# A change to a kernel

A Trainium2 kernel in raw Bass. Each change is traced through the code before it is run; then its result is given, and at the end why.

## The inputs

From the reference program:

~~~python
D_MODEL = 1024
BATCH = 1
SEQ = 512
DEPTH = 1
D_MIX = D_MODEL
ATT_WIDTH = D_MIX // 2
POOL_WIDTH = D_MIX - ATT_WIDTH
HEAD_DIM = 64
N_HEADS = ATT_WIDTH // HEAD_DIM
IDX_HEADS = 4
IDX_DIM = 64
IDX_ROPE_DIM = 32
INDEX_TOPK = 256
POOL_WINDOWS = (2, 4, 8, 16)
N_POOL_GROUPS = len(POOL_WINDOWS)
POOL_CH = POOL_WIDTH // N_POOL_GROUPS
D_FF = 2816
ROPE_THETA = 10000.0
NORM_EPS = 1e-6
Q_BLOCK = 128
IN_SPLITS = (ATT_WIDTH, ATT_WIDTH, ATT_WIDTH, IDX_HEADS * IDX_DIM, IDX_DIM, IDX_HEADS, POOL_WIDTH)
IN_COLS = sum(IN_SPLITS)
GRID_W = 64
CTX_LEN = 256
A_HEADS = 8
A_KV_HEADS = 2
A_GROUPS = A_HEADS // A_KV_HEADS
B_HEADS = 8
B_KV_HEADS = 2
B_GROUPS = B_HEADS // B_KV_HEADS
WINDOW = 128
BLOCK = 128
CONV_WIDTH = 3
LN_EPS = 1e-5
QK_EPS = 1e-6
N_MOD = 6
DEEPNORM_ALPHA = (2.0 * DEPTH) ** 0.25
DEEPNORM_BETA = (8.0 * DEPTH) ** -0.25
OFF_QA = 0
OFF_KA = OFF_QA + A_HEADS * HEAD_DIM
OFF_VA = OFF_KA + A_KV_HEADS * HEAD_DIM
OFF_QB = OFF_VA + A_KV_HEADS * HEAD_DIM
def setup_inputs(seed=0):
    out = dict(first_inputs(seed))
    for name, value in second_inputs(seed + 1).items():
        if name != "x":
            out[name + "_2"] = value
    return out
def setup_inputs(seed=0):
    import zlib
    import numpy as np
    out = dict(_drawn_inputs(seed))
    spreads = {}
    factors = {'ffn1_norm': 4.541,
     'mix_norm': 3.858,
     'q_norm': 8.0,
     'k_norm': 8.0,
     'ffn2_norm': 7.579,
     'ctx_2': 8.0,
     'c_ctx_2': 4.854,
     'b_mod_2': 6.121,
     'b_in_2': 8.0,
     'attn_sink_2': 8.0,
     'q_norm_g_2': 8.0,
     'k_norm_g_2': 8.0,
     'w_branch_a_2': 2.715,
     'w_branch_b_2': 3.194,
     'ln1_b_2': 2.873,
     'conv_b_2': 8.0,
     'ln2_b_2': 2.851}
    for name, (base, spread) in spreads.items():
        noise = np.random.default_rng([zlib.crc32(name.encode()), seed]).standard_normal(out[name].shape)
        drawn = base * np.exp(spread * noise) if base else spread * noise
        out[name] = jnp.asarray(drawn.astype(out[name].dtype))
    for name, factor in factors.items():
        out[name] = (out[name] * factor).astype(out[name].dtype)
    return out
~~~

## The kernel

This version passes the check below. Parts that the changes do not touch are left out, as marked.

~~~python
from contextlib import ExitStack
import numpy as np
import concourse.bass as bass
from concourse import mybir
F32 = mybir.dt.float32
F32R = mybir.dt.float32r
I32 = mybir.dt.int32
ALU = mybir.AluOpType
ACT = mybir.ActivationFunctionType
AX_X = mybir.AxisListType.X
P = 128
D = 1024
S = 512
KT = D // P
# ... lines 15 to 17 left out
CTX = 256
CT = CTX // P
HS = S // 2
DH = 64
NH = 8
ATT = NH * DH
NKV = 2
# ... lines 25 to 39 left out
SLOTS = 4
SLAB = 8 * P
# ... lines 42 to 62 left out
    before = np.where(col >= row, np.float32(0), neg)
    after = np.where(col <= row, np.float32(0), neg)
# ... lines 65 to 80 left out
        put("sin" + name, sin)
    return out
class Chain:
    def __init__(self, engine, sem):
        self.engine, self.sem, self.n, self.links = engine, sem, 0, 0
    def link(self, instruction):
        instruction.then_inc(self.sem, 1)
        self.n, self.links = self.n + 1, self.links + 1
        self.engine.wait_ge(self.sem, self.n)
    def loop(self, first, end, per, body):
        if first >= end:
            return
        start, links = self.n, self.links
        if end - first == 1:
            body(first)
        else:
            with self.engine.Fori(first, end) as i:
                self.n = start + (i - first) * per
                body(i)
        assert self.links - links == per, (self.links - links, per)
        self.n = start + (end - first) * per
def loop(engine, first, end, body):
    if end - first == 1:
        body(first)
    elif end > first:
        with engine.Fori(first, end) as i:
            body(i)
def build(nc, t):
    stack = ExitStack()
    with stack:
        _build(nc, t, stack)
def _build(nc, t, stack):
    stages = []
    def stage(name, slabs, width, sources):
        base = sum(s["slabs"] for s in stages)
        dmas = len(sources(0, 0))
        raw = sum(s["slabs"] // SLOTS * s["dmas"] for s in stages)
        stages.append(dict(name=name, slabs=slabs, width=width, sources=sources, base=base,
                           dmas=dmas, raw=raw, its=slabs // SLOTS))
    def kview(w):
        return w.rearrange("(k p) n -> p k n", p=P)
    def ffn(name, gate, up, up_off, down):
        for n, (f0, nf) in enumerate(PARTS_OF[name]):
            stage(f"{name}_up{n}", 2 * nf, SLAB, lambda i, j, f0=f0: [
                (0, kview(gate if j % 2 == 0 else up)[:, :, bass.ds(
                    (i * 2 + (f0 + j // 2)) * P + (up_off if j % 2 else 0), P)])])
            stage(f"{name}_down{n}", KT, nf * P, lambda i, j, f0=f0, nf=nf: [
                (0, kview(down[f0 * P:(f0 + nf) * P, :])[:, :, bass.ds((i * 4 + j) * P, P)])])
    def columns(name, w, first, n):
        stage(name, n, SLAB, lambda i, j: [(0, kview(w)[:, :, bass.ds((i * 4 + j) * P + first, P)])])
    def rows(name, w, first, width, per):
        stage(name, KT // per, per * width, lambda i, j: [
# ... lines 133 to 140 stand in the diff
    rows("q", w_in, 0, ATT, 2)
    rows("v", w_in, 2 * ATT, ATT, 2)
    columns("out1", t["w_out"][0], 0, KT)
    ffn("f2", t["ffn2_w_gate"][0], t["ffn2_w_up"][0], 0, t["ffn2_w_down"][0])
    for g in range(3):
        rows(f"proj{g}", w_in2, 512 * g, 512, 2)
    columns("gates", w_in2, 1536, 16)
    wa, wb = t["w_branch_a_2"][0], t["w_branch_b_2"][0]
    lower, upper = slice(0, DH), slice(DH, P)
    def paired_heads(w, half):
        return w.rearrange("(v k p) n -> v p k n", v=2, p=DH)[half]
    stage("merge", KT, SLAB, lambda i, j: [
        (c, paired_heads(w, half)[:, :, bass.ds((i * 4 + j) * P, P)], rows)
        for c, w in ((0, wa), (4, wb)) for half, rows in enumerate((lower, upper))])
    columns("out2", t["w_out_2"][0], 0, KT)
    ffn("f3", t["w_up_2"][0], t["w_up_2"][0], FF, t["w_down_2"][0])
    stage_of = {s["name"]: s for s in stages}
    nxt = {a["name"]: b for a, b in zip(stages, stages[1:])}
    by_act = {"idx", "pool", "q", "k", "v", "gates"}
    drain_base, totals = {}, {"v": KT, "a": 0}
    for s in stages:
        who = "a" if s["name"] in by_act else "v"
        drain_base[s["name"]] = totals[who]
        totals[who] += s["slabs"]
    def sb(name, cols, dt=F32):
        return stack.enter_context(nc.sbuf_tensor(name, [P, cols], dt))
    first_byte = {}
    def region(name, cols):
        first_byte[name] = (nc.sbuf_base, cols * 4)
        return stack.enter_context(nc.sbuf_tensor(name + "_room", [P, cols], F32))
    def at(name, where, cols, dt=F32):
        room, first = where
        base, size = first_byte[room]
        assert (first + cols) * 4 <= size, (name, room)
        return nc.alloc_sbuf_tensor_at(name, [P, cols], dt, offset=base + first * 4)
    x = sb("x", KT * S)
    region("act", 2 * KT * S)
    region("hid", 2 * KT * S)
    region("free", 8320)
    region("kv", 4608)
    region("stats", 3 * S)
    actH = at("actH", ("act", 0), KT * S, F32R)
    actL = at("actL", ("act", KT * S), KT * S, F32R)
    hidH = at("hidH", ("hid", 0), KT * S, F32R)
    hidL = at("hidL", ("hid", KT * S), KT * S, F32R)
    region("raw", SLOTS * SLAB)
    raw = at("raw", ("raw", 0), SLOTS * SLAB)
    region("high", SLOTS * SLAB)
    wH = at("wH", ("high", 0), SLOTS * SLAB, F32R)
    region("low", SLOTS * SLAB)
    wL = at("wL", ("low", 0), SLOTS * SLAB, F32R)
    region("const", N_CONST)
# ... lines 193 to 209 left out
    biasx = at("biasx", ("rope", 4 * ST * DH), 512)
# ... lines 211 to 215 left out
    vA = at("vA", ("kv", 3072), (CT + ST) * NKV * DH)
    vB = at("vB", ("kv", 3840), (CT + ST) * NKV * DH)
# ... lines 218 to 231 left out
        g, first, _ = VEC[name]
# ... lines 233 to 243 left out
    ctx_nat = at("ctx_nat", ("kv", 0), CT * D)
# ... lines 245 to 263 left out
    prob2A = [at(f"prob2A{n}", (("high", "low")[n // 4], 2 * SLAB + n % 4 * S), S) for n in range(8)]
# ... lines 265 to 272 left out
    qB0 = at("qB0", ("raw", 3 * SLAB), NH * P, F32R)
    qA1 = at("qA1", ("raw", 2 * SLAB), NH * P, F32R)
# ... lines 275 to 300 left out
    ps = stack.enter_context(nc.psum_tensor("ps", [P, 8, 512], F32))
# ... lines 302 to 310 left out
    raw_in = [sem(f"raw_in{j}") for j in range(SLOTS)]
# ... lines 312 to 315 left out
    slab_done = sem("slab_done")
    drained_v, drained_a = sem("drained_v"), sem("drained_a")
    v_step, a_step, p_step = sem("v_step"), sem("a_step"), sem("p_step")
# ... lines 319 to 368 left out
    def units1():
        for tile in range(ST):
            for head in range(NH):
                w = P * (tile + 1)
                half = (slice(0, DH), slice(DH, P))[head % 2]
                yield dict(W=w, bank=head % 4,
                           product=(qT1[half, (tile % 2 * 4 + head // 2) * P:][:, 0:P],
# ... lines 376 to 383 left out
    def key_blocks(T):
        near = [b for b in range(T + 1, T + 4) if CT <= b < CT + ST]
        return list(range(CT + ST)) if wide(T) else near + list(range(CT))
    def mask_block(T, s):
        b = key_blocks(T)[s]
        return None if wide(T) or b not in (T + 1, T + 3) or b < CT else (T + 1, T + 3).index(b)
    STEPS2 = [(T, s) for T in range(TILES2) for s in range(len(key_blocks(T)))]
    STEP_OF = {ts: i for i, ts in enumerate(STEPS2)}
# ... lines 392 to 452 left out
    SILU_BEFORE = {f"f{a}_up{n}": NF * (a - 1) + f0 for a in (1, 2) for n, (f0, _) in enumerate(PARTS)}
# ... lines 454 to 482 left out
        ring, first = (prob2B, STEP_OF[ST, 0]) if wide(T) else (prob2A, 0)
# ... lines 484 to 506 left out
    def bank(b, w=512, first=0):
        return ps[:, b, first:first + w]
# ... lines 509 to 527 left out
    def rotate(E, link, v, tmp, heads, groups, half, cos, sin, last=None):
# ... lines 529 to 558 left out
    def _(sp):
# ... lines 560 to 567 left out
        def slab(st, i, j, first=False):
# ... lines 569 to 576 left out
            for c, src, *rows in st["sources"](i, j):
                k, n = src.shape[1], src.shape[2]
                dst = raw[rows[0] if rows else slice(0, P), j * SLAB + c * P:j * SLAB + c * P + k * n].rearrange(
                    "p (k n) -> p k n", k=k)
                sp.dma_start(dst, src).then_inc(raw_in[j], 16)
        def slabs(st, first, end):
            def body(i):
                for j in range(SLOTS):
# ... lines 585 to 590 left out
        for st in stages:
            begun = 0
            if st["name"] == "f1_up0":
                for j in range(1, SLOTS):
# ... lines 595 to 601 left out
            if st["name"] == "q":
                sp.wait_ge(mod_cols, 7)
                sp.wait_ge(slab_done, stage_of["idx"]["base"])
# ... lines 605 to 609 left out
            if st["name"] == "f3_up1":
                sp.wait_ge(slab_done, stage_of["f3_up0"]["base"])
# ... lines 612 to 621 left out
    def _(pool):
# ... lines 623 to 627 left out
        for g, w in enumerate(POOL_WINDOWS):
            nc.gpsimd.memset(inv_w[:, g:g + 1], 1.0 / w).then_inc(cleared, 1)
        def lows(st, i, then=None, slots=range(SLOTS), halves=(0, 1)):
            for j in slots:
                a, w = j * SLAB, st["width"]
                for n, b in [(n, a + n * (w // 2)) for n in halves]:
                    pool.wait_ge(hi_ready, i * 8 + ((st["base"] + j) * 2 + n + 1))
                    nc.gpsimd.tensor_tensor(wL[:, b:b + w // 2], raw[:, b:b + w // 2], wH[:, b:b + w // 2].bitcast(F32),
# ... lines 636 to 639 left out
        link = chain.link
# ... lines 641 to 702 left out
        for st in stages:
# ... lines 704 to 722 left out
            else:
# ... lines 724 to 730 left out
                if st["name"] == "idx":
                    pool.wait_ge(slab_done, stage_of["ctxkv"]["base"])
# ... lines 733 to 778 left out
    def _(pe):
        def product(out, a, b, first, last):
            return nc.tensor.matmul(out, a, b, start=first, stop=last)
        def split_product(out, wh, wl, xh, xl, first, last):
            product(out, wh, xh, first, False)
            product(out, wh, xl, False, False)
            return product(out, wl, xh, False, last)
        def row_sums(n):
            pe.wait_ge(acc_done, ACC_TOTAL[n])
            for q in range(ST):
                mm = product(ps[:, 4, q:q + 1], acc[:, q * P:(q + 1) * P], ones[:, 0:1], True, True)
            mm.then_inc(row_sum, 1)
        def spread_rows(n, b=5):
            pe.wait_ge(rn_ready, n + 1)
            for q in range(ST):
                mm = product(bank(b, P, q * P), rn[:, q:q + 1].broadcast_to([P, P]), ident, True, True)
            mm.then_inc(row_bcast, 1)
        def feature_tiles(name, opH, opL, ready, K=KT, drained=drained_v, after=None, late=None, peel=0, during=None, tail=None,
                          first=None, paired=False):
            st = stage_of[name]
            def body(i, js=range(SLOTS)):
                for j in js:
                    pe.wait_ge(drained, i * 4 + (drain_base[name] + j - 3))
                    for k in range(K):
# ... lines 803 to 806 left out
                        a = j * SLAB + k * P
                        mm = split_product(bank(j), wH[:, a:a + P], wL[:, a:a + P],
# ... lines 809 to 813 left out
                    mm.then_inc(slab_done, 1)
# ... lines 815 to 820 left out
            for i in range(peel):
                if i == 0 and first:
                    first()
                elif i == 0 and paired:
                    slab_pair(name, ready, K, after=after)
                    body(0, range(2, SLOTS))
# ... lines 827 to 831 left out
        def slab_pair(name, ready, K, after=None):
            st, d0 = stage_of[name], drain_base[name]
            for ks in (range(K - 1), (K - 1,)):
                for j in range(2):
                    for k in ks:
# ... lines 837 to 841 left out
                        a = j * SLAB + k * P
                        mm = split_product(bank(j), wH[:, a:a + P], wL[:, a:a + P],
                                           hidH[:, k * S:(k + 1) * S], hidL[:, k * S:(k + 1) * S], k == 0, k == K - 1)
                        if k == K - 1:
                            mm.then_inc(slab_done, 1)
                            if after:
                                after(0, j)
        def token_tiles(name, width, bank0, before, after=None, tiles=None, inside=None, bank_free=None):
            st = stage_of[name]
            before()
            for j in range(SLOTS):
                for kk in range(2):
                    k, a = 2 * j + kk, j * SLAB + kk * width
                    pe.wait_ge(lo_ready, (st["base"] + j) * 2 + kk + 1)
                    if tiles is not None:
                        pe.wait_ge(act_ready, tiles + k + 1)
                    for q in range(ST):
                        if bank_free and k == 0:
                            pe.wait_ge(bank_free[0], bank_free[1] + q + 1)
                        xh, xl = (b[:, k * S + q * P:k * S + (q + 1) * P] for b in (actH, actL))
                        o = bank(bank0 + q, width)
                        product(o, xh, wH[:, a:a + width], k == 0, False)
                        product(o, xl, wH[:, a:a + width], False, False)
                        mm = product(o, xh, wL[:, a:a + width], False, k == KT - 1)
                        if name == "v" and k == KT - 1 and q < ST - 1:
                            mm.then_inc(v_block, 1)
                    if inside and kk == 0:
                        inside(j)
                mm.then_inc(slab_done, 1)
# ... lines 871 to 901 left out
        def first_slabs():
            pe.wait_ge(hi_ready, 1)
            for k in range(4):
                a, xh, xl = k * P, tile(actH, k), tile(actL, k)
                pe.wait_ge(act_hi, k + 1)
                product(bank(0), wH[:, a:a + P], xh, k == 0, False)
                pe.wait_ge(act_ready, k + 1)
                product(bank(0), wH[:, a:a + P], xl, False, False)
            second_x_half()
            pe.wait_ge(lo_ready, 1)
            for k in range(4):
                product(bank(0), wL[:, k * P:(k + 1) * P], tile(actH, k), False, False)
            pe.wait_ge(lo_ready, 2)
            for k in range(4, KT):
                pe.wait_ge(act_ready, k + 1)
                mm = split_product(bank(0), wH[:, k * P:(k + 1) * P], wL[:, k * P:(k + 1) * P],
                                   tile(actH, k), tile(actL, k), False, k == KT - 1)
            mm.then_inc(slab_done, 1)
            for j in range(1, SLOTS):
                pe.wait_ge(drained_v, 4 + [X_BANK[m] for m in X_LAST].index(j) + 1)
                for k in range(KT):
                    if k in (0, KT // 2):
                        pe.wait_ge(lo_ready, j * 2 + (1 if k == 0 else 2))
                    a = j * SLAB + k * P
                    mm = split_product(bank(j), wH[:, a:a + P], wL[:, a:a + P],
# ... lines 927 to 929 left out
                mm.then_inc(slab_done, 1)
# ... lines 931 to 940 left out
        def token_halves(name, ready, K, seen, early, hook):
            st, d0 = stage_of[name], drain_base[name]
            slab_pair(name, ready, K)
            for j in range(2, SLOTS):
                pe.wait_ge(lo_ready, (st["base"] + j + 1) * 2)
                pe.wait_ge(drained_v, d0 + j - 3)
                for k in range(K):
                    a = j * SLAB + k * P
                    mm = split_product(bank(j), wH[:, a:a + P], wL[:, a:a + P],
                                       hidH[:, k * S:(k + 1) * S], hidL[:, k * S:(k + 1) * S], k == 0, k == K - 1)
                    early(j, k)
                mm.then_inc(slab_done, 1)
            for half in range(2):
                for j in range(SLOTS):
# ... lines 955 to 959 left out
                    for k in range(K):
                        a = j * SLAB + k * P
                        mm = split_product(bank(j, HS, half * HS), wH[:, a:a + P], wL[:, a:a + P],
                                           half_of(hidH, k, half), half_of(hidL, k, half), k == 0, k == K - 1)
                        if k == K - 1:
                            mm.then_inc(slab_done if half else half_done, 1)
# ... lines 966 to 989 left out
        def third_slabs():
            st, d0 = stage_of["f3_up0"], drain_base["f3_up0"]
            for half in range(2):
                for js in ((0, 1, 2), (3,)):
                    for k in range(KT):
                        for j in js:
# ... lines 996 to 1002 left out
                            a = j * SLAB + k * P
                            mm = split_product(bank(j, HS, half * HS), wH[:, a:a + P], wL[:, a:a + P],
                                               half_of(actH, k, half), half_of(actL, k, half), k == 0, k == KT - 1)
                            if half == 1 and k == KT - 1:
                                mm.then_inc(slab_done, 1)
# ... lines 1008 to 1016 left out
        def up_down(name, hid0, first_hook, during=None):
            for n, (f0, nf) in enumerate(PARTS_OF[name]):
                hooked = ctx_sums("f1_up1") if (name, n) == ("f1", 1) else first_hook if n == 0 else None
                sums = mod_hook(name, n) if (name, n) in MOD_FIRST else None
                if name == "f1" and n == 2:
                    context_turn()
                ready = (act_low, KT - DVE_LOWS) if name == "f3" else (act_ready, ACT_BEFORE[name])
                feature_tiles(f"{name}_up{n}", actH, actL, ready, after=hooked,
                              peel={("f2", 1): 2, ("f1", 1): 4}.get((name, n), 1 if n == 0 or sums else 0), late=sums,
                              first={("f1", 0): first_slabs, ("f3", 0): third_slabs}.get((name, n)))
                if (name, n) == ("f3", 2):
                    last_down((hid_ready, hid0 + f0), nf)
                    continue
                if name == "f1" and n < 2:
                    feature_tiles(f"f1_down{n}", hidH, hidL, (hid_ready, hid0 + f0), K=nf,
                                  after=ctx_sums(f"f1_down{n}"), peel=2, paired=True)
                    continue
                feature_tiles(f"{name}_down{n}", hidH, hidL, (hid_ready, hid0 + f0), K=nf,
                              after=(lambda i, j, nf=nf, sums=sums: (i, j) == (0, 1) and sums(nf // 2 - 1)) if sums else None,
                              during=during if n == 2 else None, peel=1, paired=True)
        def norm_hook(n):
            def after(i, j):
                if (i, j) == (0, 0):
                    row_sums(n)
                if (i, j) == (0, 1):
                    spread_rows(n)
            return after
        def mod_sums(i, ctx_too):
            pe.wait_ge(mod_half, (i + 1) * 2)
            if not isinstance(i, int) or i > 0:
                pe.wait_ge(mod_cols, i)
            for q in range(8 if ctx_too else 4):
                mm = nc.tensor.transpose(bank(6 + q // 4, P, q % 4 * P), mod_acc[:, q * P:(q + 1) * P], ident)
            mm.then_inc(mod_sum, 1)
        def context_turn():
            pe.wait_ge(ctx_in, 16)
            pe.wait_ge(mod_cols, 4)
            pe.wait_ge(stat_out, 1)
            pe.wait_ge(cols_ready, 1)
            for k in range(KT):
                for q in range(CT):
                    mm = nc.tensor.transpose(bank(4 + k // 2, P, (k % 2) * CTX + q * P),
                                             ctx_nat[:, q * D + k * P:q * D + (k + 1) * P], ident)
            mm.then_inc(ctx_T, 1)
        def mod_hook(name, n):
            def sums(i):
                if (name, n) == ("f1", 2) and isinstance(i, int) and i == 0:
                    pe.wait_ge(ctx_drained, KT)
                if (name, n) == ("f2", 1) and not (isinstance(i, int) and i == 0):
                    return
                mod_sums(i + MOD_FIRST[name, n], False)
            return sums
        up_down("f1", 0, None)
# ... lines 1070 to 1089 stand in the diff
            pe.wait_ge(rn_ready, 2)
            pe.wait_ge(mod_cols, 7)
        token_tiles("idx", IDX_COLS, 4, before_idx)
        def idx_turns():
            pe.wait_ge(idx_rot, ST)
            for q in range(ST):
                a = q * IDX_COLS
                for pair in range(2):
                    nc.tensor.transpose(bank(4 + pair, P, q * P), pi[:, a + pair * P:a + (pair + 1) * P], ident)
                mm = nc.tensor.transpose(ps[0:IDX_DIM, 6, q * P:(q + 1) * P], pi[:, a + 2 * P:a + 2 * P + IDX_DIM], ident)
            mm.then_inc(idx_T, 1)
        def idx_score(n):
            q, head = n // IDX_HEADS + 1, n % IDX_HEADS
            if n == 0:
                pe.wait_ge(stat_out, 2)
                pe.wait_ge(qi_zero, 2)
                pe.wait_ge(idx_cols, 4)
                pe.wait_ge(idx_keys, 2)
            if n >= 4:
                pe.wait_ge(idx_rel, n - 3)
            product(bank(4 + n % 4, P * (q + 1)), qiT[:, head * S + q * P:][:, 0:P], kiT[:, 0:P * (q + 1)],
                    True, True).then_inc(idx_qk, 1)
        st = stage_of["pool"]
        for j in range(SLOTS):
            pe.wait_ge(lo_ready, (st["base"] + j + 1) * 2)
            pe.wait_ge(drained_v, drain_base["ctxkv"] + j + 1)
            for k in range(KT):
                a = j * SLAB + k * P
                mm = split_product(bank(j), wH[:, a:a + P], wL[:, a:a + P], actH[:, k * S:(k + 1) * S],
                                   actL[:, k * S:(k + 1) * S], k == 0, k == KT - 1)
                if k == KT - 1:
                    mm.then_inc(slab_done, 1)
                if j * KT + k >= 2 * KT + 4:
                    idx_score(j * KT + k - (2 * KT + 4))
            if j == 0:
                pe.wait_ge(drained_a, drain_base["idx"] + 4)
                spread_rows(1, 7)
            if j == 1:
                idx_turns()
        token_tiles("k", ATT, 4, lambda: None, bank_free=(idx_rel, 8))
        token_tiles("q", ATT, 0, lambda: pe.wait_ge(drained_a, drain_base["pool"] + 4))
        def before_v():
            pe.wait_ge(drained_a, drain_base["k"] + 4)
            pe.wait_ge(k_scaled, 1)
        def pool_product(g):
            if g < 2:
                pe.wait_ge(v_late, g + 1)
            if g == 0:
                pe.wait_ge(pooled, 4)
                pe.wait_ge(misc_in, MISC_DMAS * 16 + 16)
            if g >= 1:
                pe.wait_ge(hid_ready, NF + g)
                pe.wait_ge(qk_out, (2, 4, 4, 6)[g])
            product(bank(POOL_BANK[g]), pool_w[:, g * P:(g + 1) * P], u_pool[:, g * S:(g + 1) * S],
                    True, True).then_inc(pool_mm, 1)
        def tile_turn(q):
            if q:
                pe.wait_ge(qk_out, 2 * q)
            if q > 1:
                pe.wait_ge(attn_out, q - 1)
            for src, b in zip((q1, k1), TURN1_BANK[q]):
                if src is k1:
                    pe.wait_ge(k_rot, q + 1)
                elif q < 2:
                    pe.wait_ge(qk_rot, q + 1)
                else:
                    pe.wait_ge(q_rot, q - 1)
                for pair in range(4):
                    mm = nc.tensor.transpose(bank(b, P, pair * P), src[:, q * ATT + pair * P:][:, 0:P], ident)
                mm.then_inc(qk_T, 1)
        def attn1_turn(k, tiles):
            for q in tiles:
                mm = nc.tensor.transpose(bank(AT1_BANK[k], P, q * P), attn1[:, q * ATT + k * P:][:, 0:P], ident)
            return mm
        def during1(n):
            if n in TILE_TURN:
                pe.wait_ge(hid_ready, NF + POOLED_BY[n])
                tile_turn(TILE_TURN[n])
            if n in POOL_AT:
                pool_product(POOL_AT[n])
# ... lines 1170 to 1183 left out
        def logit_pair(n):
# ... lines 1185 to 1188 left out
            for u in group1[n:n + 2]:
                q, keys = u["product"]
                product(bank(u["bank"], u["W"]), q, keys, True, True).then_inc(att_qk, 1)
# ... lines 1192 to 1203 left out
        def first_attention():
            def values(n):
# ... lines 1206 to 1214 left out
                for b, v in enumerate(u["v"]):
                    mm = product(bank(6 + g % 2, DH, head * DH), probT1[:, (n % 2) * 768 + b * P:][:, 0:P], v,
# ... lines 1217 to 1226 left out
        def logits2(n):
# ... lines 1228 to 1243 left out
            for key, w in pieces:
                out = flat[:, at_col:at_col + w]
                if wide(T):
                    mm = product(out, own, kHB[:, key:key + w], True, True)
                else:
                    product(out, own, kHA[:, key:key + w], True, False)
                    mm = product(out, own[0:DH + 1], kLA[0:DH + 1, key:key + w], False, True)
# ... lines 1251 to 1263 left out
        def turned_logits(T, e, kv):
# ... lines 1265 to 1278 left out
            product(out, kH[:, a:a + P], queries(T, kv), True, False)
            mm = product(bank(4 + kv), kL[rows, a:a + P], shifted_q[T % 2 * 2 + kv][rows, :], False, m is None)
            if m is not None:
                mm = product(out, maskR[:, m * P:(m + 1) * P], identR[:].unsqueeze(1).broadcast_to([P, 4, P]), False, True)
            mm.then_inc(turned_qk, 1)
        def step_values(T, e):
            v, b = (vB if wide(T) else vA), key_blocks(T)[e]
# ... lines 1286 to 1290 left out
            for kv, half in enumerate((lower, upper)):
                mm = product(ps[half, 7, :], v[:, b * NKV * DH + kv * DH:][:, 0:DH], prob2(T, e, kv)[:],
                             e == 0, e == last_step(T))
            mm.then_inc(step_pv, 1)
        def totals_spread(T):
# ... lines 1296 to 1303 left out
            for kv, half in enumerate((lower, upper)):
                mm = product(ps[half, 6, :], unit[:], total2(T, kv)[:], True, True)
# ... lines 1306 to 1337 left out
        def out1_part(j, ks):
            for k in ks:
                if j == 0 and k < 4:
                    pe.wait_ge(hid_ready, NF + 4 + k + 1)
                a = j * SLAB + k * P
                mm = split_product(bank(j), wH[:, a:a + P], wL[:, a:a + P],
                                   hidH[:, k * S:(k + 1) * S], hidL[:, k * S:(k + 1) * S], k == 4, k == 3)
            return mm
        def first_out1():
            base = stage_of["out1"]["base"]
# ... lines 1348 to 1355 left out
            out1_part(0, range(4)).then_inc(slab_done, 1)
            out1_part(1, range(4, KT))
            out1_part(1, range(4)).then_inc(slab_done, 1)
            out1_part(2, range(4, KT))
            out1_part(2, range(4)).then_inc(slab_done, 1)
            out1_part(3, range(4)).then_inc(slab_done, 1)
# ... lines 1362 to 1398 left out
        merge_base = stage_of["merge"]["base"]
        def merge_part(j, ks):
            pe.wait_ge(lo_ready, (merge_base + j + 1) * 2)
            for k in ks:
                if j == 0:
                    pe.wait_ge(attn_low, len(HIGHS) if k >= 4 else highs_to("tile", 3))
                a = j * SLAB + k * P
                mm = split_product(bank(j + 4 * (k // 4)), wH[:, a:a + P], wL[:, a:a + P],
# ... lines 1407 to 1413 left out
        for before in LAST_VALUES[last_step(TILES2 - 1) + 1]:
# ... lines 1415 to 1417 left out
        for j in range(SLOTS):
            merge_part(j, range(4, KT)).then_inc(slab_done, 1)
        for j in range(SLOTS):
            pe.wait_ge(lo_ready, (merge_base + 4 + j + 1) * 2)
            pe.wait_ge(drained_v, drain_base["merge"] + j + 1)
            for k in range(KT):
                a = j * SLAB + k * P
                mm = split_product(bank(j + 4 * (k // 4)), wH[:, a:a + P], wL[:, a:a + P],
                                   actH[:, k * S:(k + 1) * S], attnL[:, k * S:(k + 1) * S], k % 4 == 0, k % 4 == 3)
            mm.then_inc(slab_done, 1)
        def provisional_mean(j, k):
# ... lines 1429 to 1432 left out
            product(bank(4), ones[:], acc[:], True, True)
            for q in range(ST):
                mm = product(ps[:, 5, 8 + q:9 + q], acc[:, q * P:(q + 1) * P], ones[:, 0:1], True, True)
            mm.then_inc(mean_sum, 1)
        def moments(half):
            pe.wait_ge(*((drained_v, drain_base["out2"] + KT) if half else (half_drained, 4)))
            pe.wait_ge(sq_added, 4 * (half + 2))
            for q in (2 * half, 2 * half + 1):
                product(ps[:, 5, q:q + 1], acc[:, q * P:(q + 1) * P], ones[:, 0:1], True, True)
                mm = product(ps[:, 5, 4 + q:5 + q], sq[:, q * P:(q + 1) * P], ones[:, 0:1], True, True)
            mm.then_inc(row_sum, 1)
        def spread_moments(half):
            pe.wait_ge(rn_ready, 4 + half)
            for q in (2 * half, 2 * half + 1):
                product(bank(6, P, q * P), rn[:, q:q + 1].broadcast_to([P, P]), ident, True, True)
                mm = product(bank(7, P, q * P), ln_mean[:, q:q + 1].broadcast_to([P, P]), ident, True, True)
# ... lines 1449 to 1454 left out
    def _(act):
        chain = Chain(act, a_step)
        link = chain.link
# ... lines 1458 to 1460 left out
        def load_mod(chunk, halves=range(2)):
            for half in halves:
                if not isinstance(chunk, int) or chunk > 0:
                    act.wait_ge(mod_half, chunk * 2 + (half - 1))
                act.dma_start(mod_raw[:, half * 2048:(half + 1) * 2048].rearrange("p (k n) -> p k n", k=4),
                              kview(t["w_mod_2"][0])[:, 4 * half:4 * half + 4, bass.ds(chunk * 512, 512)]
                              ).then_inc(mod_in[half], 16)
        def split(st, i, j):
            if st is None:
                return
            a, w = j * SLAB, st["width"]
            act.wait_ge(raw_in[j], i * (16 * st["dmas"]) + 16 * (st["raw"] + st["dmas"]))
            if st["name"] != "f1_up0" or not isinstance(i, int):
                act.wait_ge(slab_done, i * 4 + (st["base"] + j - 3))
            for b in (a, a + w // 2):
                nc.scalar.activation(wH[:, b:b + w // 2], raw[:, b:b + w // 2], ACT.Copy).then_inc(hi_ready, 1)
        def slabs(name, per, drain, finish=None, unroll=False, last=None):
            st = stage_of[name]
            def body(i, then, k):
                for j in range(SLOTS):
# ... lines 1481 to 1498 left out
        def half_of_first_slab(half, landed):
            act.wait_ge(landed, 16)
            nc.scalar.activation(wH[:, half * 512:half * 512 + 512], raw[:, half * 512:half * 512 + 512],
# ... lines 1502 to 1509 left out
        for j in range(1, SLOTS):
            split(stage_of["f1_up0"], 0, j)
# ... lines 1512 to 1518 left out
        for dst, src in ((gain1[:, 0:DH], t["q_norm"]), (gain1[:, DH:], t["k_norm"]),
                         (gain2[:, 0:DH], t["q_norm_g_2"]), (gain2[:, DH:], t["k_norm_g_2"]),
                         (sink[:, 0:NH], t["attn_sink_2"]),
                         (biasx[:, 0:256], t["b_in_2"][:, 512:768]), (biasx[:, 256:512], t["b_in_2"][:, 1280:1536])):
            act.dma_start(dst, src.broadcast_to([P, src.shape[1]])).then_inc(misc_in, 16)
        act.dma_start(ctx_nat[:].rearrange("p (q d) -> p q d", q=CT),
                      t["ctx_2"][0].rearrange("(q p) d -> p q d", p=P)).then_inc(ctx_in, 16)
        act.wait_ge(cols_ready, 1)
        for n, name in enumerate(("c", "c_ctx")):
# ... lines 1528 to 1565 left out
        slabs("ctxkv", 0, nothing)
        def token_stage(name, bank0, into, width, wait=None, first=None, order=range(ST)):
            st = stage_of[name]
            for j in range(SLOTS - 1):
# ... lines 1570 to 1572 left out
            if name != "v":
                act.wait_ge(slab_done, st["base"] + SLOTS)
# ... lines 1575 to 1582 left out
            if not first:
                split(nxt[name], 0, SLOTS - 1)
# ... lines 1585 to 1601 left out
        for j in range(SLOTS):
            if j == 3:
                relus(4, 12)
            act.wait_ge(slab_done, stage_of["pool"]["base"] + j + 1)
            nc.scalar.activation(tile(u_pool, j), bank(j), ACT.Copy).then_inc(drained_a, 1)
            split(stage_of["k"], 0, j)
# ... lines 1608 to 1616 left out
        def tile_columns(q):
            into = (qT1[:, q % 2 * 4 * P:][:, 0:4 * P].rearrange("p (a s) -> p a s", a=4),
                    kT1[:].rearrange("p (a s) -> p a s", a=4)[:, :, q * P:(q + 1) * P])
            for n, b in enumerate(TURN1_BANK[q]):
# ... lines 1621 to 1626 left out
        def during1(n):
# ... lines 1628 to 1631 left out
            if n == 9:
                split(stage_of["out1"], 0, SLOTS - 1)
# ... lines 1634 to 1674 left out
        def gate(i, j):
            act.wait_ge(slab_done, i * 4 + (stage_of["gates"]["base"] + j + 1))
# ... lines 1677 to 1684 left out
        def last_gates(i):
            merge = stage_of["merge"]
# ... lines 1687 to 1700 left out
            for n, a in enumerate((0, 2 * P)):
# ... lines 1702 to 1751 left out
        def second_attention():
            for T, e in STEPS2:
                if (T, e) == (0, 0):
                    act.wait_ge(slab_done, stage_of["merge"]["base"])
# ... lines 1756 to 1775 left out
                if (T, e) in SPLIT_AT:
                    split(stage_of["merge"], 0, SPLIT_AT[T, e])
# ... lines 1778 to 1799 left out
        out2, third = stage_of["out2"], stage_of["f3_up0"]
# ... lines 1801 to 1832 left out
        def conv(name, n0):
            def drain(i, j):
                chan = i * 2 + (PARTS3[n0][0] + j // 2 + (NF if j % 2 else 0))
                buf = (cg, cu)[j % 2][:, (j // 2) * S:(j // 2 + 1) * S]
                act.wait_ge(slab_done, i * 4 + (stage_of[name]["base"] + j + 1))
# ... lines 1838 to 1853 left out
        def squared(n, first=0):
# ... lines 1855 to 1897 left out
    def _(dve):
        chain = Chain(dve, v_step)
        link = chain.link
        V = nc.vector
# ... lines 1902 to 1956 left out
        def mod_products(chunk, half, ctx_too):
            dve.wait_ge(mod_in[half], chunk * 16 + 16)
            n = 2 if ctx_too else 1
            for kk in range(4):
                w = mod_raw[:, (half * 4 + kk) * 512:][:, 0:512]
                for m in range(n):
                    k = half * 4 + kk
# ... lines 1964 to 1968 left out
                    if kk < 3 or m < n - 1:
# ... lines 1970 to 1983 left out
        def hidden(name, i, q, hid0):
            st, d0 = stage_of[name], drain_base[name]
            f = i * 2 + q
            dve.wait_ge(slab_done, i * 4 + (st["base"] + 2 * q + 1))
            V.tensor_tensor(g1[:], bank(2 * q), rB[:], ALU.mult).then_inc(drained_v, 1)
            dve.wait_ge(slab_done, i * 4 + (st["base"] + 2 * q + 2))
# ... lines 1990 to 1996 left out
        def add_down(name):
            st, d0 = stage_of[name], drain_base[name]
            def body(i, hook=None):
                for j in range(SLOTS):
# ... lines 2001 to 2003 left out
                    dve.wait_ge(slab_done, i * 4 + (st["base"] + j + 1))
# ... lines 2005 to 2020 left out
        def last_down(name, scale, gain, act0, hi0, sq0, acc0):
            st, d0 = stage_of[name], drain_base[name]
            link(V.memset(acc[:], 0.0))
            def body(i):
                for j in range(SLOTS):
                    m = i * 4 + j
                    dve.wait_ge(slab_done, i * 4 + (st["base"] + j + 1))
                    V.scalar_tensor_tensor(tile(x, m), bank(j), scale, tile(x, m), ALU.mult, ALU.add).then_inc(drained_v, 1)
                    dve.wait_ge(drained_v, i * 4 + (d0 + j + 1))
                    dve.wait_ge(act_hi, i * 4 + (hi0 + j + 1))
                    V.scalar_tensor_tensor(tile(actL, m), tile(x, m), col(gain, m), tile(actH, m).bitcast(F32),
                                           ALU.mult, ALU.subtract).then_inc(act_ready, 1)
                    dve.wait_ge(sq_ready, i * 4 + (sq0 + j + 1))
                    add_term(sq[:], i * 4 + (acc0 + j + 1))
            chain.loop(0, 2, 0, body)
            dve.wait_ge(act_ready, act0 + KT)
        def context_operand():
            dve.wait_ge(ctx_T, 1)
            for k in range(KT):
                hi, lo = (c[k // 4][:, (k % 4) * CTX:(k % 4 + 1) * CTX] for c in (hcH, hcL))
                V.tensor_scalar(h[:, (k % 2) * CTX:][:, 0:CTX], bank(4 + k // 2, CTX, (k % 2) * CTX), modx[:, 8 + k:9 + k],
                                modx[:, k:k + 1], ALU.mult, ALU.add).then_inc(ctx_drained, 1)
                dve.wait_ge(ctx_drained, k + 1)
                link(V.tensor_copy(hi, h[:, (k % 2) * CTX:][:, 0:CTX]))
                V.tensor_tensor(lo, h[:, (k % 2) * CTX:][:, 0:CTX], hi.bitcast(F32), ALU.subtract).then_inc(hc_ready, 1)
            dve.wait_ge(hc_ready, KT)
        def modded(name, n, i, hid0):
            chunk = i + MOD_FIRST[name, n]
            hidden(f"{name}_up{n}", i, 0, hid0)
            if not (isinstance(i, int) and i == 0):
                mod_columns(chunk - 1, False)
            mod_products(chunk, 0, False)
            hidden(f"{name}_up{n}", i, 1, hid0)
            mod_products(chunk, 1, False)
        def context_part(hid0):
            for i in range(4):
                hidden("f1_up1", i, 0, hid0)
                if i % 2 == 0:
                    mod_columns(1 + i // 2, True)
                mod_products(2 + i // 2, i % 2, True)
                hidden("f1_up1", i, 1, hid0)
            mod_columns(3, True)
        def modded_part(name, n, nf, hid0):
            modded(name, n, 0, hid0)
            chain.loop(1, nf // 2, 2 * 3 + 1, lambda i: modded(name, n, i, hid0))
            mod_columns(nf // 2 - 1 + MOD_FIRST[name, n], False)
        for n, (f0, nf) in enumerate(PARTS):
            if n == 2:
                link(V.tensor_scalar(modx[:, 8:16], modx[:, 8:16], 1.0, None, ALU.add))
                context_operand()
            if n == 2:
                modded_part("f1", n, nf, f0)
            elif n == 1:
                context_part(f0)
            else:
                chain.loop(0, nf // 2, 0, lambda i, f0=f0: [hidden("f1_up0", i, q, f0) for q in range(2)])
            if n < 2:
                add_down(f"f1_down{n}")
            else:
                last_down("f1_down2", 0.5, "mix_norm", KT, KT, KT, ACC_TOTAL[0])
# ... lines 2081 to 2093 stand in the diff
        tk = tA[:, 0:2 * P].rearrange("p (n d) -> p n d", d=DH)
        link(V.tensor_tensor(tk, kb, kb, ALU.mult))
        link(V.tensor_reduce(small[:, 0:4], tk, AX_X, ALU.add))
        link(V.tensor_scalar(small[:, 0:4], small[:, 0:4], 1.0 / DH, QK_EPS, ALU.mult, ALU.add))
        rsqrt(small[:, 128:132], small[:, 0:4], 4)
        link(V.tensor_tensor(kb, kb, small[:, 128:132].unsqueeze(2).broadcast_to([P, 4, DH]), ALU.mult))
        V.tensor_tensor(kb, kb, gain2[:, DH:].unsqueeze(1).broadcast_to([P, 4, DH]), ALU.mult).then_inc(kctx_ready, 2)
        dve.wait_ge(kctx_ready, 2)
        link(V.tensor_scalar(sink[:, NH:], sink[:, 0:NH], -1.0, None, ALU.mult))
        def gained_tables(cos, sin, gain, groups, half):
            for n in range(2):
                g = gain[:, n * DH:(n + 1) * DH]
                c = ropeT[:, 2 * n * ST * DH:][:, 0:ST * DH].rearrange("p (q d) -> p q d", q=ST)
                s = ropeT[:, (2 * n + 1) * ST * DH:][:, 0:ST * DH].rearrange("p (q d) -> p q d", q=ST)
                link(V.tensor_tensor(c, cos.rearrange("p (q d) -> p q d", q=ST),
                                     g.unsqueeze(1).broadcast_to([P, ST, DH]), ALU.mult))
                for r in range(groups):
                    for to, frm in ((0, half), (half, 0)):
                        a = 2 * r * half
                        link(V.tensor_tensor(s[:, :, a + to:a + to + half],
                                             sin.rearrange("p (q d) -> p q d", q=ST)[:, :, a + to:a + to + half],
                                             g[:, a + frm:a + frm + half].unsqueeze(1).broadcast_to([P, ST, half]),
                                             ALU.mult))
        dve.wait_ge(tables_in, 16)
        gained_tables(cv("cos1"), cv("sin1"), gain1, 1, DH // 2)
        for q in range(ST):
            dve.wait_ge(drained_a, drain_base["idx"] + q + 1)
            v = pi[:, q * IDX_COLS:][:, 0:(IDX_HEADS + 1) * IDX_DIM].rearrange("p (h d) -> p h d", d=IDX_DIM)[:, :, 0:IDX_ROT]
            tmp = tA[:, 0:(IDX_HEADS + 1) * IDX_ROT].rearrange("p (h d) -> p h d", d=IDX_ROT)
            rotate(V, link, v, tmp, IDX_HEADS + 1, 1, IDX_ROT // 2, cv("cosi")[:, q * IDX_ROT:(q + 1) * IDX_ROT],
                 cv("sini")[:, q * IDX_ROT:(q + 1) * IDX_ROT], last=idx_rot)
            dve.wait_ge(idx_rot, q + 1)
        wi = pi[:].rearrange("p (q c) -> p q c", q=ST)[:, :, IDX_COLS - IDX_HEADS:]
        link(V.tensor_scalar(wi, wi, IDX_SCALE, None, ALU.mult))
        rows_spread(1, 7)
        dve.wait_ge(idx_T, 1)
        dve.wait_ge(qi_zero, 2)
        for head in range(IDX_HEADS):
            half = (lower, upper)[head % 2]
            V.tensor_copy(qiT[half, head * S + P:(head + 1) * S], ps[half, 4 + head // 2, P:S]).then_inc(idx_cols, 1)
        def mask_of(q):
            return work[:, P * (q * (q + 1) // 2 - 1):][:, 0:P * (q + 1)]
        for n in range((ST - 1) * IDX_HEADS):
            q, head = n // IDX_HEADS + 1, n % IDX_HEADS
            w, m = P * (q + 1), mask_of(q)
            r, c = rel_room[n % 8][:, 0:w], pi[:, q * IDX_COLS + IDX_COLS - IDX_HEADS + head:][:, 0:1]
            dve.wait_ge(idx_rel, n + 1)
            if head == 0:
                V.tensor_scalar(m, r, c, None, ALU.mult).then_inc(idx_rel_used, 1)
            else:
                V.scalar_tensor_tensor(m, r, c, m, ALU.mult, ALU.add).then_inc(idx_rel_used, 1)
            dve.wait_ge(idx_rel_used, n + 1)
            if head == IDX_HEADS - 1:
                link(V.tensor_tensor(m[:, q * P:], m[:, q * P:], cv("causal"), ALU.add))
        def pick(q, first=0, end=TOPK // 8):
# ... lines 2149 to 2181 left out
        def rest_of_v(n):
            if n == 1:
                pick(3, 5, 6)
                for q, (done, count) in ((1, (v_block, 2)), (3, (slab_done, stage_of["v"]["base"] + SLOTS))):
# ... lines 2186 to 2259 left out
        def before_second():
            for n, pieces in enumerate((EARLY_PARTS[:5], EARLY_PARTS[5:7], (), EARLY_PARTS[7:9], EARLY_PARTS[9:10], (),
# ... lines 2262 to 2301 left out
        for n, (f0, nf) in enumerate(PARTS):
# ... lines 2303 to 2317 left out
        st, d0 = stage_of["f2_down2"], drain_base["f2_down2"]
        def modulated(i):
            for j in range(SLOTS):
                m = i * 4 + j
                dve.wait_ge(slab_done, i * 4 + (st["base"] + j + 1))
# ... lines 2323 to 2335 left out
        def natural_parts(g, q):
            x, v = pairs_of(q), [b[:, (CT + q) * P:(CT + q + 1) * P].rearrange("p (h d) -> p h d", d=DH) for b in (vA, vB)]
# ... lines 2338 to 2343 left out
        for g in range(3):
            dve.wait_ge(slab_done, stage_of[f"proj{g}"]["base"] + SLOTS)
# ... lines 2346 to 2379 left out
        def merge(i):
            for j in range(SLOTS):
                m = i * 4 + j
                dve.wait_ge(slab_done, i * 4 + (stage_of["merge"]["base"] + j + 1))
# ... lines 2384 to 2391 left out
        def gated_tile(name, i, j, gate0):
            m = i * 4 + j
            dve.wait_ge(slab_done, i * 4 + (stage_of[name]["base"] + j + 1))
            V.scalar_tensor_tensor(tile(x, m), bank(j), modc[:, bass.ds(m + gate0, 1)], tile(x, m),
                                   ALU.mult, ALU.add).then_inc(drained_v, 1)
        def half_tile(name, half, j, gate0, seen):
            m = 4 + j
            xh = half_of(x, m, half)
            if half:
                dve.wait_ge(slab_done, stage_of[name]["base"] + m + 1)
            else:
                dve.wait_ge(half_done, seen + j + 1)
            V.scalar_tensor_tensor(xh, bank(j, HS, half * HS), modc[:, gate0 + m:gate0 + m + 1], xh,
                                   ALU.mult, ALU.add).then_inc(drained_v if half else half_drained, 1)
        def residual(name, gate0):
            chain.loop(0, 2, 0, lambda i: [gated_tile(name, i, j, gate0) for j in range(SLOTS)])
# ... lines 2408 to 2415 left out
        base, acc0 = 3 * KT, ACC_TOTAL[2]
# ... lines 2417 to 2431 left out
        out2_slabs = stage_of["out2"]["base"]
# ... lines 2433 to 2436 left out
        def second_tile(half, j):
            m, seen = 4 + j, drain_base["out2"] + 4
            xh, a, src = half_of(x, m, half), acc[:, half * HS:][:, 0:HS], bank(j, HS, half * HS)
            dve.wait_ge(*((slab_done, out2_slabs + m + 1) if half else (half_done, j + 1)))
            V.scalar_tensor_tensor(xh, src, modc[:, 16 + m:17 + m], xh, ALU.mult, ALU.add).then_inc(x_second, 1)
# ... lines 2442 to 2465 left out
        def normal_two(n):
            half, k = n // KT, n % KT
            xs = [half_of(x, k, half), half_of(x, k + 1, half)]
            for xh in xs:
                V.tensor_tensor(xh, xh, bank(7, HS, half * HS), ALU.subtract).then_inc(less_mean, 1)
            for m, xh in enumerate(xs):
                dve.wait_ge(less_mean, n + m + 1)
                V.tensor_tensor(xh, xh, bank(6, HS, half * HS), ALU.mult).then_inc(normed_x, 1)
# ... lines 2474 to 2491 left out
        for j in range(SLOTS):
# ... lines 2493 to 2520 left out
        def conv(i, n):
            name, (f0, nf) = f"f3_up{n}", PARTS3[n]
            s, d = stage_of[name], drain_base[name]
            before = 2 * f0
            for j in range(SLOTS):
# ... lines 2526 to 2541 left out
        for n, (f0, nf) in enumerate(PARTS3):
# ... lines 2543 to 2549 left out
        for j in range(SLOTS):
# ... lines 2551 to 2664 left out
~~~

## The check

Each version is built for the chip and then run in the instruction-level simulator with its race detector on. The run must end, and the outputs must be finite and agree with the reference within bounds. A version can fail by a data race, a semaphore race, a deadlock, NaN or inf, wrong values, a read of memory that it has not written, or a refusal by the build. The simulator fills memory that was never written with NaN and refuses most reads of bytes that still belong to an earlier tile.

## Change 1, to the kernel above

~~~diff
--- before.py
+++ after.py
@@ -133,8 +133,8 @@
             (0, kview(w)[:, j * per:(j + 1) * per, first:first + width])])
     w_in, w_in2 = t["w_in"][0], t["w_in_2"][0]
     ffn("f1", t["ffn1_w_gate"][0], t["ffn1_w_up"][0], 0, t["ffn1_w_down"][0])
-    stage("ctxkv", 4, SLAB, lambda i, j: [(0, kview(w_in2)[:, 4 * (j % 2):4 * (j % 2) + 4,
-                                               (512, 1280)[j // 2]:(512, 1280)[j // 2] + 256])])
+    stage("ctxkv", 4, SLAB, lambda i, j: [
+        (4 * g, kview(w_in2)[:, 2 * j:2 * j + 2, first:first + 256]) for g, first in enumerate((512, 1280))])
     rows("idx", w_in, 3 * ATT, IDX_COLS, 2)
     columns("pool", w_in, 3 * ATT + IDX_COLS, 4)
     rows("k", w_in, ATT, ATT, 2)
@@ -1070,20 +1070,21 @@
         st = stage_of["ctxkv"]
         for j in range(SLOTS):
             pe.wait_ge(lo_ready, (st["base"] + j + 1) * 2)
-            for kk in range(4):
-                if (j, kk) == (2, 2):
+            for kk in range(2):
+                if (j, kk) == (2, 1):
                     row_sums(1)
-                k, a = 4 * (j % 2) + kk, j * SLAB + kk * 256
+                k = 2 * j + kk
                 pe.wait_ge(hc_ready, k + 1)
                 at_k = (k % 4) * CTX
+                wh, wl = (w[:, j * SLAB:(j + 1) * SLAB].rearrange("p (g k n) -> p k g n", g=2, k=2)[:, kk] for w in (wH, wL))
                 for q in range(CT):
-                    b = 2 * (j // 2) + q
                     if k == 0:
-                        pe.wait_ge(drained_v, drain_base["ctxkv"] - 3 + b)
+                        pe.wait_ge(drained_v, drain_base["ctxkv"] - 3 + q)
+                    o = bank(q).rearrange("p (g n) -> p g n", g=2)
                     xh, xl = (c[k // 4][:, at_k + q * P:at_k + (q + 1) * P] for c in (hcH, hcL))
-                    product(bank(b, 256), xh, wH[:, a:a + 256], k == 0, False)
-                    product(bank(b, 256), xl, wH[:, a:a + 256], False, False)
-                    mm = product(bank(b, 256), xh, wL[:, a:a + 256], False, k == KT - 1)
+                    product(o, xh, wh, k == 0, False)
+                    product(o, xl, wh, False, False)
+                    mm = product(o, xh, wl, False, k == KT - 1)
             mm.then_inc(slab_done, 1)
         def before_idx():
             pe.wait_ge(act_ready, 2 * KT)
@@ -2081,13 +2082,12 @@
         row_scale(1, RMS_EPS)
         dve.wait_ge(misc_in, MISC_DMAS * 16)
         kc = kctx[:].rearrange("p (q v b d) -> p q v b d", q=CT, v=NKV, b=2)
+        dve.wait_ge(slab_done, stage_of["ctxkv"]["base"] + SLOTS)
         for g, v in ((0, vA), (1, vB)):
-            dve.wait_ge(slab_done, stage_of["ctxkv"]["base"] + 2 * g + 2)
             for q in range(CT):
-                b = 2 * g + q
-                link(V.tensor_tensor(kc[:, q, :, g, :], bank(b, P).rearrange("p (v d) -> p v d", d=DH),
+                link(V.tensor_tensor(kc[:, q, :, g, :], bank(q, P, g * 256).rearrange("p (v d) -> p v d", d=DH),
                                      biasx[:, g * 256:g * 256 + P].rearrange("p (v d) -> p v d", d=DH), ALU.add))
-                V.tensor_tensor(v[:, q * P:(q + 1) * P], bank(b, P, P), biasx[:, g * 256 + P:g * 256 + 256],
+                V.tensor_tensor(v[:, q * P:(q + 1) * P], bank(q, P, g * 256 + P), biasx[:, g * 256 + P:g * 256 + 256],
                                 ALU.add).then_inc(drained_v, 1)
         dve.wait_ge(drained_v, drain_base["ctxkv"] + 4)
         kb = kctx[:].rearrange("p (n b d) -> p n b d", b=2, d=DH)[:, :, 1, :]
~~~

### Trace

1. The hunks in order.
 - Hunk 1, stage `ctxkv`: still 4 slabs of width SLAB, but slab j now has two sources (g = 0, 1), rows k = 2j and 2j+1, 256 columns each. It touches `raw`, `raw_in[j]` and `dmas` (1 to 2).
 - Hunk 2, PE `ctxkv`: `kk in range(2)`, `row_sums(1)` at (2,1), `wh`/`wl` views of [P, 2, 256], and outputs in banks 0 and 1 at 512 columns instead of banks 0 to 3 at 256. It touches `hc_ready`, `drained_v` and `slab_done`.
 - Hunk 3, DVE drain: one wait for all four slabs, then reads of `bank(q, P, g*256)` and `bank(q, P, g*256 + P)`, with `drained_v` still incremented four times.

2. Slab layout. In `slab`, the destination is `raw[..., j*SLAB + c*P : ... + k*n]`. With c = 0 and 4 and k*n = 2*256 = 512, the sources fill columns 0–511 and 512–1023, so all 1024 are written. For j = 3 the rows are k = 6, 7, in bounds for KT = 8. Is the order what PE reads? `"p (g k n) -> p k g n"` with g=2, k=2 gives n=256; index kk leaves steps 512 over g and 1 over n. Element (g, kk, n) sits at 512g + 256kk + n, which is where the DMA puts it. This closes.

3. DMA counts. Does a second DMA per slab break `raw_in`? `dmas = len(sources(0, 0))` becomes 2, `raw` sums `its * dmas` over earlier stages, and ACT `split` waits `16 * (st["raw"] + st["dmas"])`. The wait therefore asks for both increments of 16, and later stages get a base one larger. An intermediate value is not used here, which matters because the Trainium skill's DMA page says that only the full count means the data has landed. Closed by the `split` wait.

4. Operands. The moving operand is [P, 2, 256] F32R in SBUF, 512 columns; the stationary one is 128 columns. The output `bank(q)` is 512 fp32, which is 2 KiB and exactly one bank. The PSUM page gives one bank and 512 fp32 as the limit for one matmul. Partitions come from dim 0, and later dims step inside a row. Legal.

5. Accumulation. For bank 0 the group opens at j=0, kk=0 (k=0, `start`) and closes at j=3, kk=1 (k=7); bank 1 is the same. Does a second `start` clear the other half of a bank? Both g halves are written by one instruction, so each bank holds one group. The middle trip j=1, kk=1 is k=3, uses `at_k = 3*256` in chunk 0; k=4 moves to chunk 1 at 0. Values are right: context tokens in partitions, columns 512–767 and 1280–1535 of `w_in2` in the two halves.

6. Entry to banks 0 and 1. PE waits `drained_v >= base - 3 + q`, with base = `drain_base["ctxkv"]`. The `f1_down2` drains of its last four tiles reach base-3, base-2, base-1, base, for banks 0 to 3. Bank 0 needs base-3 and bank 1 needs base-2, and those are the waits. Banks 2 and 3 are no longer touched here.

7. `row_sums(1)` moves to (2,1), with `hc_ready` then known to be only 5. It writes bank 4. Could DVE still be reading context transposes there? Bank 4 holds k = 0, 1, drained before `hc_ready` 2. Closed.

8. Progress. DVE's `row_scale(1, RMS_EPS)` needs the row sums issued by PE in slab 2; after that DVE waits `slab_done` at base + 4 slabs. PE's slabs 2 and 3 need `lo_ready`, `hc_ready` and earlier `drained_v` values, none of which the new DVE wait holds up in the printed code. No cycle.

9. DVE drain values. For g = 0 the reads are columns 0–127 (keys) and 128–255 (values) of bank q; for g = 1 they are 256–383 and 384–511. These match step 2 and the biases. The wait on the fourth slab covers all matmuls, including the last into bank 0, since that wait's increment is on a later matmul and the TensorE page says matmuls complete in order.

10. Release of the banks. The four increments now come in this order:
 - base+1: g=0, q=0, bank 0.
 - base+2: g=0, q=1, bank 1.
 - base+3: g=1, q=0, bank 0 again.
 - base+4: g=1, q=1, bank 1 again.
 
 Formerly b = 2g+q, so base+b+1 meant that bank b was finished. Who reuses the banks? The `pool` stage: `pe.wait_ge(drained_v, drain_base["ctxkv"] + j + 1)`, then `split_product(bank(j), ...)`. At j = 0 PE waits only base+1 and then writes all of bank 0. DVE's g=1 reads of bank 0, `bank(0, P, 256)` and `bank(0, P, 384)`, come after the base+1 increment; the second of them is the instruction that carries base+3. The count that is waited for does not cover them.

11. Does something else order them? Between `ctxkv` and `pool` PE runs `before_idx` and `token_tiles("idx", ...)`.
 - `act_ready >= 2 * KT` is met by `last_down` of `f1_down2`, before the drain on DVE.
 - `rn_ready >= 2` comes from `row_scale(1, ...)`, also before the drain.
 - `mod_cols >= 7` counts `mod_columns` calls, and the printed calls before this point precede the drain in DVE order.
 - `lo_ready` for `idx` and for pool slab 0 comes from GpSimd after ACT's `hi_ready`; the printed waits there are on `raw_in` and `slab_done`, not on DVE's drain.
 - `drained_a >= drain_base["idx"] + 4` stands after j = 0, under `if j == 0`, so it comes too late for bank 0.
 - `idx_turns`, whose `idx_rot` wait does cover the whole drain, stands after j = 1.
 
 Some ACT and GpSimd lines of this stretch are left out; the printed ones give no edge.

12. Bank 1 at j = 1: the wait is base+2, while its last read is base+4. The `drained_a` wait and `spread_rows(1, 7)` precede it, but `rn_ready` 2 is early, and no printed wait ties ACT's `idx` drain to DVE's. The same gap shows. At j = 2 the wait is base+3 and the banks are 2 and 3, which are free.

13. How it would show. The `idx` stage is 96 matmuls long, so in time DVE's short reads very likely finish first and the values would stay right. What is missing is the order: PE's bank 0 write follows only base+1, and a race detector judges by the edges. A schedule with DVE slow lets PE overwrite, or collide in, the same bank and quadrants.

14. Weighing. Layout, DMA counts, accumulation and entry waits hold. The remaining fault is the release of banks 0 and 1: `drain_base["ctxkv"] + j + 1` in the untouched pool stage now promises less than it did. The expected first failure is a data race on PSUM bank 0 between DVE's g=1 reads and PE's first pool matmul. The doubt that remains lies in an edge within left-out lines.

Verdict before the run: it fails with a data race (chance of passing: 12 in 100).

### Result

The version failed with a data race.

~~~text
PsumBankConflict: PSUM bank conflict (core 0): PE WRITE(ps) and the earlier DVE READ(ps) both use PSUM bank 0, partitions 0-31, and nothing orders them: the earlier instruction is DVE instruction #313 and engine PE is only synchronized with DVE instructions through #309.
Prior Instruction I-14698 : DVE TensorTensor wait:S[v_step]>=124 out=[dt.float32@vB_67_set:[[768, 128], [1, 128]]] in=[dt.float32@ps_set+384:[[4096, 128], [1, 128]], dt.float32@biasx_61_set+384:[[512, 128], [1, 128]]] op=AluOpType.add  update:S[drained_v]++1
Current Instruction I-4968 :  PE Matmult wait:S[drained_v]>=77 out=[dt.float32@ps_set:[[4096, 128], [1, 512]]] in=[dt.float32r@actH_49_set:[[4096, 128], [1, 512]], dt.float32r@wH_54_set:[[4096, 128], [1, 128]]] start_tensor_calc=True stop_tensor_calc=False tile_size=(128, 128) tile_position=(0, 0) 
~~~

## Trying a fix

Step 10 found this fault: PE's wait drained_v>=77 reaches DVE #309, while #313 reads ps+384, bank 0, carrying base+3. The pool stage's wait must cover base+3 for bank 0 and base+4 for bank 1, the gap of step 12; the drain can stay unchanged.

~~~diff
--- before.py
+++ after.py
@@ -1114,5 +1114,5 @@
         for j in range(SLOTS):
             pe.wait_ge(lo_ready, (st["base"] + j + 1) * 2)
-            pe.wait_ge(drained_v, drain_base["ctxkv"] + j + 1)
+            pe.wait_ge(drained_v, drain_base["ctxkv"] + min(j + 3, SLOTS))
             for k in range(KT):
                 a = j * SLAB + k * P
~~~

The counts become 79 for bank 0 and 80 for banks 1 to 3. Key reads are linked ahead of the value reads that raise them, so each bank's last reader is covered. The drain needs only ctxkv products and earlier signals, so no printed cycle appears, and no count exceeds base+4. The remaining risk is a left-out line that relied on the old slab or bank order, which the first message could have hidden. Chance of passing: 88 in 100.

The patched version passed the check.

The pass confirms that waits for base+3 at j = 0 and base+4 from j = 1 on order the reuse of banks 0 and 1; it does not show the bank 1 wait needed by itself, and the patched version was not run on a chip. The patch cures the fault and keeps the change whole. Bank 0 is freed only at the third drain; putting `q` outside `g` in the DVE drain would allow base+2.

## Why change 1 failed

The rule, from the Trainium skill's PSUM page, is that accesses of two engines to one bank and quadrant must be ordered, whichever columns they touch. Before the change b = 2*g + q gave each bank one drain, so count base+j+1 did mean that bank j was free. A chip would be exposed too: an overlap raises `PSUM_COLLISION` with wrong data, though the idx matmuls in between may hide it.

The trace in hindsight. Step 10 decided it: it listed what each of the four increments released and set that against the pool wait at j = 0. The message bears out the pair. Step 11 rested partly on left-out ACT and GpSimd lines; the message settles that doubt for bank 0. Step 13's view that DVE very likely finishes first is a guess about time: the message calls the DVE read the earlier instruction, which fits it, but gives no times. The second place, step 12's bank 1 at j = 1, is likely real but was not reported; the patched version waits for base+4 there, which is the count after bank 1's last read.

To carry over. When a change packs several results into one PSUM bank, recount which increment follows the last read of each bank, and compare it with every later wait that reuses the bank, including waits in stages the change does not touch.
